# A change to a kernel

A Trainium2 kernel in raw Bass. Each change is traced through the code before it is run; then its result is given, and at the end why.

## The inputs

From the reference program:

~~~python
D_MODEL = 1024
BATCH = 1
SEQ = 256
DEPTH = 2
N_MIXERS = 2
N_SSD = (DEPTH + 1) // 2
N_FOX = DEPTH // 2
EPS = 1e-6
SSD_EXPAND = 2
SSD_D_INNER = SSD_EXPAND * D_MODEL
SSD_HEAD_DIM = 64
SSD_HEADS = SSD_D_INNER // SSD_HEAD_DIM
SSD_GROUPS = 4
SSD_HPG = SSD_HEADS // SSD_GROUPS
SSD_STATE = 128
SSD_CONV = 4
SSD_CHUNK = 128
SSD_CONV_DIM = SSD_D_INNER + 2 * SSD_GROUPS * SSD_STATE
SSD_IN_DIM = SSD_D_INNER + SSD_CONV_DIM + SSD_HEADS
FOX_HEAD_DIM = 64
FOX_HEADS = D_MODEL // FOX_HEAD_DIM
FOX_D = FOX_HEADS * FOX_HEAD_DIM
FOX_IN_DIM = 4 * FOX_D + FOX_HEADS
Q_BLOCK = 128
D_FF = 2816
FFN_CONV = 3
DEPTH_2 = 1
N_META = 16
BLOCK = 128
MLA_HEADS = 8
QK_NOPE = 64
QK_ROPE = 32
V_HEAD = 64
Q_LORA = 256
KV_LORA = 128
ROPE_THETA = 10000.0
MLA_WIDTH = MLA_HEADS * V_HEAD
CONV_CH = 512
CONV_K = 31
CONV_WIDTH = CONV_CH
MIX_WIDTH = MLA_WIDTH + CONV_WIDTH
IN_COLS = 2 * CONV_CH + Q_LORA + KV_LORA + QK_ROPE
N_KEYS = 128
N_EXPERTS = N_KEYS * N_KEYS
PEER_HEADS = 8
def setup_inputs(seed=0):
    out = dict(first_inputs(seed))
    for name, value in second_inputs(seed + 1).items():
        if name != "x":
            out[name + "_2"] = value
    return out
def setup_inputs(seed=0):
    import zlib
    import numpy as np
    out = dict(_drawn_inputs(seed))
    spreads = {}
    factors = {'mix_norm_g': 3.358,
     'ffn_norm_g': 4.5,
     'ssd_conv_b': 3.243,
     'ssd_norm_g': 4.706,
     'fox_q_norm_g': 8.0,
     'fox_k_norm_g': 8.0,
     'ffn_conv_b': 6.569,
     'g_mix_norm_2': 3.02,
     'g_q_2': 5.916,
     'g_kv_2': 3.88,
     'conv_b_2': 3.1,
     'g_conv_ln_2': 13.636,
     'b_conv_ln_2': 13.439,
     'g_out_attn_2': 16.05,
     'g_out_conv_2': 16.586,
     'g_ffn_norm_2': 32.053,
     'g_final_2': 7.969}
    for name, (base, spread) in spreads.items():
        noise = np.random.default_rng([zlib.crc32(name.encode()), seed]).standard_normal(out[name].shape)
        drawn = base * np.exp(spread * noise) if base else spread * noise
        out[name] = __import__('jax').numpy.asarray(drawn.astype(out[name].dtype))
    for name, factor in factors.items():
        out[name] = (out[name] * factor).astype(out[name].dtype)
    return out
~~~

## The kernel

This version passes the check below. Parts that the changes do not touch are left out, as marked.

~~~python
import math
import numpy as np
import concourse.bass as bass
from concourse import mybir
F32 = mybir.dt.float32
F32R = mybir.dt.float32r
BF16 = mybir.dt.bfloat16
U32 = mybir.dt.uint32
I32 = mybir.dt.int32
ACT = mybir.ActivationFunctionType
ALU = mybir.AluOpType
AX = mybir.AxisListType
P = 128
# ... lines 14 to 19 left out
EPS = 1e-6
UNIT = 2048
INNER = 2048
GROUPS = 4
STATE = 128
HEADS = 32
HPG = 8
HD = 64
# ... lines 28 to 41 left out
U_Z = U_XS + 8
U_SOUT = U_Z + 8
U_FFN0 = U_SOUT + 8
FFN_UNITS = FT + FT // 2
U_FQ = U_FFN0 + FFN_UNITS
U_FOUT = U_FQ + 16
# ... lines 48 to 55 left out
RING = 3
GT = 4
GROUPS_OF_TOKENS = SEQ // GT
HALF = UNIT // 2
# ... lines 60 to 96 left out
def build(nc, A, out):
# ... lines 98 to 111 left out
    raw, hi, lo = [], [], []
    ident = sb("ident", [P, P])
    stat = sb("stat", [P, 128])
# ... lines 115 to 150 left out
    rs = sb("rs", [P, 3, 32])
# ... lines 152 to 160 left out
    xdt = sb("xdt", [P, NT, INNER])
    dec = [sb("dec0", [P, HPG, P]), sb("dec1", [P, HPG, P], at=xn_at + 8192)]
    xdst = sb("xdst", [P, HPG, HD], at=xn_at + 12288)
    st_t = sb("st_t", [P, 512], at=xn_at + 14336)
    y_tm = sb("y_tm", [P, NT, INNER])
# ... lines 166 to 262 left out
    ps = nc.alloc_psum_tensor("ps", [P, 8, 512], F32)
    def gate_half(b, part):
        return ps[:, 4 + 2 * b:6 + 2 * b, :].rearrange("p q (t h j) -> p j (q t) h", t=2, h=2)[:, :, :, part]
# ... lines 266 to 283 left out
    def bc(ap, axis, shape):
        return ap.unsqueeze(axis).broadcast_to(shape)
# ... lines 286 to 293 left out
    def sig_v(ins, s):
        signal("v", ins, s)
# ... lines 296 to 302 left out
    def pe_a(pe, s, outs, x=None, ready=None, middle=None):
        xh_, xl_ = x or (xc[:], xcl[:])
        wh, wl = cv3(hi[s][:]), cv3(lo[s][:])
# ... lines 306 to 314 left out
    def pe_b(pe, s, outs, width=256, x=None, ready=None, middle=None):
        wh, wl = cv3(hi[s][:]), cv3(lo[s][:])
# ... lines 317 to 326 left out
    def pe_w(pe, s, bh, bl, first_k, last_k, upper=None):
        wh = hi[s][:].rearrange("p (a b) -> p a b", a=2)
        wl = lo[s][:].rearrange("p (a b) -> p a b", a=2)
        for c in range(KC):
# ... lines 331 to 333 left out
            for kk in range(2):
                m = three(pe, o, wh[:, kk, c * P:(c + 1) * P], wl[:, kk, c * P:(c + 1) * P], bh[:, kk, :], bl[:, kk, :],
                          first_k and kk == 0 and c % 2 == 0, last_k and kk == 1 and c % 2 == 1)
# ... lines 337 to 375 left out
    def rsqrt(v, chain, dst, src, n, x=None, y=None, t=None, eps=None):
        m_, w = dst.shape[0], dst.shape[1]
        if x is None:
            x, y, t = (rs[0:m_, q, 0:w] for q in range(3))
        if eps is not None:
            chain(v.scalar_tensor_tensor(x, src, 1.0 / n, eps, ALU.mult, ALU.add))
        elif src is not None:
            chain(v.tensor_scalar(x, src, 1.0 / n, EPS, ALU.mult, ALU.add))
        chain(v.tensor_scalar(y.bitcast(I32), x.bitcast(I32), -0.5, 1597463007.0, ALU.mult, ALU.add))
        for q in range(3):
            chain(v.tensor_tensor(t, x, y, ALU.mult))
            chain(v.scalar_tensor_tensor(t, t, -0.5, y, ALU.mult, ALU.mult))
            chain(v.scalar_tensor_tensor(dst if q == 2 else y, t, 1.5, y, ALU.add, ALU.mult))
    def dve_low(v, q, k, g, src, xh_, xl_):
        v.wait_ge(x_hi, 4 * k + q + 1)
        for c in (2 * q, 2 * q + 1):
            ins = v.scalar_tensor_tensor(xl_[:, c, :], src(c), cols[:, g + c:g + c + 1] if isinstance(g, int) else g[:, c:c + 1],
                                         xh_[:, c, :].bitcast(F32), ALU.mult, ALU.subtract)
# ... lines 394 to 426 left out
        low(2)
        low(3)
    def dve_rows(v, k):
        v.wait_ge(ssq_mm, k + 1)
        rsqrt(v, chain_v, rrow[:, META:], ps[:, 2, 0:SEQ], D, tmp[0][:, 0:SEQ], ps[:, 2, SEQ:2 * SEQ], tmp[0][:, SEQ:2 * SEQ])
    def dve_cols(v, k):
        v.wait_ge(ssq_mm, k + 1)
        rsqrt(v, chain_v, rc[:, 0:NT], ps[:, 3, 0:NT], D, rs[:, 0, 0:NT], ps[:, 3, 16:18], rs[:, 2, 0:NT])
# ... lines 435 to 462 stand in the diff
        else:
            g = lambda kk: cols[:, gain + 2 * n + kk:gain + 2 * n + kk + 1]
            for kk in range(2):
                ins = v.tensor_scalar(oh[:, n % 2, kk], src[:, kk, :], g(kk), None, ALU.mult)
            chain_v(ins)
            for kk in range(2):
                ins = v.scalar_tensor_tensor(ol[:, n % 2, kk], src[:, kk, :], g(kk), oh[:, n % 2, kk].bitcast(F32), ALU.mult, ALU.subtract)
            sig_v(ins, o_ready)
    def dve_out(v, nv, gain, u0, done0, between=None):
        for n in range(nv):
            if between is not None:
                between(n)
            out_split(v, n, gain, u0, done0)
    def split_hi(act, u, slot, rnd):
        act.wait_ge(raw_in[slot], 16 * rnd)
        act.wait_ge(unit_used, u - 2)
        nc.scalar.activation(hi[slot][:], raw[slot][:], ACT.Copy).then_inc(hi_done, 1)
# ... lines 480 to 487 left out
    cb_mm, xdt_made, row_mm, dec_ready, m_ready, y_mm, yoff_mm = (
        sem(n) for n in ("cb_mm", "xdt_made", "row_mm", "dec_ready", "m_ready", "y_mm", "yoff_mm"))
    xdst_ready, st_mm, st_ready, z_evac, y_added, gated, g_ssq, y_ready = (
        sem(n) for n in ("xdst_ready", "st_mm", "st_ready", "z_evac", "y_added", "gated", "g_ssq", "y_ready"))
# ... lines 492 to 512 left out
    def _(sp):
        def load(slot, src, last):
# ... lines 515 to 517 left out
            sp.dma_start(raw[slot][:], src).then_inc(raw_in[slot], 16)
        def run(u0, name, idx):
            for n, i in enumerate(idx):
                u = u0 + n
# ... lines 522 to 534 left out
        run(U_SOUT, "w_sout", range(8))
        def ffn(l, u0):
            run(u0, f"w_up{l}", range(2))
            with nc.sync.Fori(1, FT // 2) as i:
                parts = [(f"w_up{l}", sp.snap(i * 2)), (f"w_up{l}", sp.snap(i * 2 + 1)), (f"w_down{l}", sp.snap(i - 1))]
                split = [sp.snap(i * 3 + (u0 - 3 + n)) for n in range(3)]
                for n, (name, idx) in enumerate(parts):
                    slot = (u0 + 2 + n) % RING
# ... lines 543 to 545 left out
                    sp.dma_start(raw[slot][:], src).then_inc(raw_in[slot], 16)
            run(u0 + FFN_UNITS - 1, f"w_down{l}", [FT // 2 - 1])
        ffn(0, U_FFN0)
        run(U_FQ, "w_fox", FOX_ORDER)
        run(U_FOUT, "w_fout", range(4))
# ... lines 551 to 555 left out
        def load_half(name, j, q):
            src = A[name][j] if isinstance(j, int) else A[name][bass.ds(j, 1)].rearrange("o p n -> (o p) n")
            sp.dma_start(raw[q // 2][:, (q % 2) * HALF:(q % 2 + 1) * HALF], src).then_inc(e_raw_in[q], 16)
# ... lines 559 to 599 left out
    CORE = [(g, c) for g in range(GROUPS) for c in range(NT)]
    @block.gpsimd
    def _(pool):
        g = nc.gpsimd
        chain = Chain(pool, pool_c)
        chain(g.memset(ident[:], 0.0))
        chain(g.affine_select(ident[:], ident[:], [[-1, P]], ALU.not_equal, 1.0, base=0, channel_multiplier=1))
        chain(g.memset(ones[:], 1.0))
        chain(g.affine_select(tri[:], ones[:], [[1, P]], ALU.is_ge, 0.0, base=0, channel_multiplier=-1))
        chain(g.tensor_copy(identb[:], ident[:]))
        chain(g.memset(negm[:], 0.0))
# ... lines 611 to 617 stand in the diff
                pool.wait_ge(hi_done, u + 1)
                second(u % RING).then_inc(lo_done, 1)
            with nc.gpsimd.Fori(a, b) as i:
                for s in range(RING):
                    pool.wait_ge(hi_done, i * RING + (s + 1))
                    second(s).then_inc(lo_done, 1)
            for u in range(b * RING, last):
                pool.wait_ge(hi_done, u + 1)
                second(u % RING).then_inc(lo_done, 1)
        pool.wait_ge(lo_done, 1)
        def skip(i):
            gr, c = CORE[i]
            cut = slice(gr * 512, (gr + 1) * 512)
            heads = rows[:, ROWS["dskip"] + gr * HPG:ROWS["dskip"] + (gr + 1) * HPG]
            g.tensor_tensor(y_tm[:, c, cut].rearrange("p (a b) -> p a b", a=HPG), x_tm[:, c, cut].rearrange("p (a b) -> p a b", a=HPG),
                            bc(heads, 2, [P, HPG, HD]), ALU.mult).then_inc(skip_made, 1)
# ... lines 634 to 643 left out
        with nc.gpsimd.Fori(0, PAIRS // 2) as i:
            for q in range(4):
                part = slice((q % 2) * HALF, (q % 2 + 1) * HALF)
                pool.wait_ge(e_hi_done, i * 4 + (q + 1))
                g.tensor_tensor(lo[q // 2][:, part], raw[q // 2][:, part], hi[q // 2][:, part].bitcast(F32),
                                ALU.subtract).then_inc(u_lo_done, 1)
# ... lines 650 to 654 left out
    def _(pe):
# ... lines 656 to 663 left out
        def cumsum():
# ... lines 665 to 668 left out
            for c in range(NT):
                for part in range(3):
                    m = pe.matmul(ps[part * HEADS:(part + 1) * HEADS, 5, (c + 1) * P:(c + 2) * P], dtv[:, 1, c, :], tri[:],
                                  start=True, stop=True)
            m.then_inc(acs_mm, 1)
        def xs_turn(v):
# ... lines 675 to 678 left out
            for c in range(NT):
                for f in range(2):
                    m = pe.transpose(ps[:, 2 + v % 2, (c * 2 + f) * P:(c * 2 + f + 1) * P],
                                     xsf[v % 2][:, f, c * P:(c + 1) * P], ident[:])
            m.then_inc(xs_filled, 1)
        def first_unit():
            wh, wl = cv3(hi[0][:]), cv3(lo[0][:])
            for _ in range(WARM):
                pe.matmul(ps[:, 7, 0:P], ones[:], ident[:], start=True, stop=True)
# ... lines 688 to 702 left out
        def ssd():
            pe.wait_ge(consts, 1)
            for u in range(12):
# ... lines 706 to 716 left out
                if u == 3:
                    pe.wait_ge(xbc_silu, 2)
                    for g in range(GROUPS):
                        m = pe.transpose(ps[:, 2, g * P:(g + 1) * P], bct[:, g, 0:P], ident[:])
# ... lines 721 to 730 left out
            def rowbc(i):
# ... lines 732 to 735 left out
                for q in range(2):
                    pe.matmul(ps[:, 4 + q, :], negm[:, T2 - P:], bc(identb[:], 1, [P, 4, P]), start=True, stop=False)
                    for r in range(4 * q, 4 * q + 4):
                        hd = g * HPG + r
                        m = pe.matmul(ps[:, 4 + q, (r % 4) * P:(r % 4 + 1) * P], head_at[0:3 * HEADS, hd:hd + 1].broadcast_to([3 * HEADS, P]),
                                      sum_rows[0:3 * HEADS, c * P:(c + 1) * P], start=False, stop=r % 4 == 3)
                m.then_inc(row_mm, 1)
            def y_diag(i):
                pe.wait_ge(m_ready, i + 1)
                if i >= 1:
                    pe.wait_ge(y_added, i)
# ... lines 747 to 753 stand in the diff
                    pe.matmul(ps[:, 7, :], bct[:, GROUPS + g, P:2 * P], st_t[:], start=True, stop=True).then_inc(yoff_mm, 1)
            def cb(g):
                for c in range(NT):
                    m = pe.matmul(ps[:, 2, c * P:(c + 1) * P], bct[:, g, c * P:(c + 1) * P],
                                  bct[:, GROUPS + g, c * P:(c + 1) * P], start=True, stop=True)
                m.then_inc(cb_mm, 1)
            z_unit(0)
            xs_turn(7)
            for i, (g, c) in enumerate(CORE):
                rowbc(i)
                if i >= 1:
                    y_diag(i - 1)
# ... lines 766 to 772 left out
                if i == 0:
                    pe.wait_ge(xs_evac, 9)
                    pe.wait_ge(xdt_made, 8)
                if c == 0:
                    if g >= 2:
                        pe.wait_ge(y_ready, g - 1)
                    pe.wait_ge(xdst_ready, g + 1)
                    if g >= 1:
# ... lines 781 to 788 stand in the diff
            def up(j, u, par, slot):
                pe.wait_ge(hi_done, u + 1)
                pe.wait_ge(lo_done, u + 1)
                if not isinstance(j, int) or j >= 2:
                    pe.wait_ge(f_read, j + (b - 1))
                first = isinstance(j, int) and j == 0
                pe_a(pe, slot, [ps[:, par, 0:SEQ], ps[:, par, SEQ:2 * SEQ]], ready=4 * k if first else None,
                     middle=(lambda: pe_squares(pe, k, True, False)) if first else None)
            def down(n, half, u, slot, first_k, last_k):
# ... lines 798 to 800 left out
                pair = slice(2 * half, 2 * half + 2)
                if first_k:
                    pe.wait_ge(h_kept, 4 * k)
                pe_w(pe, slot, hdh[:, pair], hdl[:, pair], first_k, last_k)
            def turn(i, half, first_k):
                up(i * 2, i * 3 + (u0 - 1), 0, (u0 + 2) % RING)
                up(i * 2 + 1, i * 3 + u0, 1, u0 % RING)
                down(i - 1, 1 - half, i * 3 + (u0 + 1), (u0 + 1) % RING, first_k, False)
            up(0, u0, 0, u0 % RING)
            up(1, u0 + 1, 1, (u0 + 1) % RING)
# ... lines 811 to 815 left out
            down(FT // 2 - 1, 0, u0 + FFN_UNITS - 1, (u0 + FFN_UNITS - 1) % RING, False, True)
        def fox():
            H = FH
            def turn(n):
# ... lines 820 to 822 left out
                for t in range(NT):
                    pe.transpose(ps[0:DA, b, t * P:(t + 1) * P], fq[:, t, n, :], ident[:])
                for t in range(NT):
                    m = pe.transpose(ps[0:DA, b, (2 + t) * P:(3 + t) * P], fk[:, t, n, :], ident[:])
# ... lines 827 to 838 left out
            def turn_p(n):
# ... lines 840 to 842 left out
                for i in range(3):
                    m = pe.transpose(ps[:, 4, i * P:(i + 1) * P], pr[n % 2][:, i, :], ident[:])
                m.then_inc(pt_filled, 1)
            def values(n):
# ... lines 847 to 851 left out
                o = [ps[:, b, (t * 4 + r) * HD:(t * 4 + r + 1) * HD] for t in range(NT)]
                pt = prt[n % 2]
                val = lambda t: fv[:, t, n * HD:(n + 1) * HD]
# ... lines 855 to 890 left out
            def fill(n):
# ... lines 892 to 894 left out
                for kk in range(2):
                    for t in range(NT):
                        c = (2 * n + kk) * P
                        m = pe.transpose(ps[:, n % 2, (kk * 2 + t) * P:(kk * 2 + t + 1) * P], xn[:, t, c:c + P], ident[:])
                m.then_inc(o_filled, 1)
            def out_unit(n):
                unit_wait(pe, U_FOUT + n)
                pe.wait_ge(o_ready, 8 + n + 1)
                pe_w(pe, (U_FOUT + n) % RING, oh[:, n % 2], ol[:, n % 2], n == 0, n == 3, (o_evac, 4) if n == 0 else None)
# ... lines 904 to 922 left out
        def mla():
# ... lines 924 to 956 left out
            for k in range(2):
                for t in range(NT):
                    m = pe.transpose(ps[:, 2, (k * 2 + t) * P:(k * 2 + t + 1) * P], tmp[1][:, t * 256 + k * P:t * 256 + (k + 1) * P], ident[:])
            m.then_inc(lat_f, 1)
            pe.wait_ge(lat_n, 2)
            pe.transpose(ps[:, 3, 0:META], tmp[2][0:META, 0:P], ident[0:META, 0:META])
            for t in range(NT):
                m = pe.transpose(ps[:, 3, META + t * P:META + (t + 1) * P], tmp[2][:, (1 + t) * P:(2 + t) * P], ident[:])
# ... lines 965 to 979 left out
            for i, (c, m_) in enumerate(toks):
                b0 = 4 + 2 * (i % 2)
                if i == 2:
                    pe.wait_ge(ukv_evac, 1)
                    pe.wait_ge(mqk_ready, 1)
                    for n in range(MH):
                        m = pe.transpose(ps[0:QD, 0, n * META:(n + 1) * META], mk[0:META, 0, n, :], ident[0:META, 0:META])
# ... lines 987 to 1076 left out
            for t in range(NT):
                for c in range(CT):
                    m = pe.transpose(ps[:, t, c * P:(c + 1) * P], ca[:, c, t * P:(t + 1) * P], ident[:])
# ... lines 1080 to 1087 left out
        def routing():
# ... lines 1089 to 1097 left out
            for n in range(NT * PH // 2):
# ... lines 1099 to 1101 left out
                for r in range(2):
                    hd = 2 * q + r
                    m = pe.matmul(ps[:, 2 + n % 2, r * 256:(r + 1) * 256], qp[:, hd, t * P:(t + 1) * P], keys[:, hd, :],
# ... lines 1105 to 1107 left out
            for t in range(NT):
                for c in range(KC):
                    m = pe.transpose(ps[:, 4 + 2 * t + c // 4, (c % 4) * P:(c % 4 + 1) * P], h[:, c, t * P:(t + 1) * P], ident[:])
                    if c % 4 == 3:
                        m.then_inc(ht_filled, 1)
        def experts():
# ... lines 1114 to 1123 left out
            def u_half(m, s, f):
                q = slice(f * HALF, (f + 1) * HALF)
                wh, wl = cv3(hi[s][:, q]), cv3(lo[s][:, q])
# ... lines 1127 to 1137 left out
            def lists():
                pe.wait_ge(lst_in, 1)
                for w, src in enumerate((sif_sel[0], sif_sel[1], tv)):
                    for t in range(NT):
                        c = (w % 2) * SEQ + t * P
                        m = pe.transpose(ps[:, 2 + w // 2, c:c + P], src[:, t].rearrange("p a b -> p (a b)"), ident[:])
# ... lines 1144 to 1167 left out
            def v_pair(m, s, first, last):
                pe.wait_ge(w_ready, m + 1)
                for f in range(2):
                    q = slice(f * HALF, (f + 1) * HALF)
                    pe.wait_ge(e_hi_done, m * 2 + (V_HALF + f + 1))
                    pe.wait_ge(v_lo_done, m * 2 + (f + 1))
                    for t in range(NT):
                        for n in range(2):
                            c = f * HALF + n * 512
                            mm = three(pe, ps[:, 4 + 2 * t + n, :], wgh[s][:, f, t * P:(t + 1) * P], wgl[s][:, f, t * P:(t + 1) * P],
                                       hi[s][:, c:c + 512], lo[s][:, c:c + 512], first and f == 0, last and f == 1)
# ... lines 1179 to 1197 left out
    def _(act):
# ... lines 1199 to 1209 left out
        for u in range(RING):
            act.wait_ge(raw_in[u], 16)
            s.activation(hi[u][:], raw[u][:], ACT.Copy).then_inc(hi_done, 1)
# ... lines 1213 to 1215 left out
        def softplus_neg(e, l, src, ready, n, e_sem, l_sem):
            act.wait_ge(ready, n)
            sig_a(s.activation(e, src, ACT.Exp, scale=-1.0), e_sem)
            act.wait_ge(e_sem, 1)
            sig_a(s.activation(l, e, ACT.Ln, bias=1.0), l_sem)
        def ssd():
# ... lines 1222 to 1225 left out
            for u in range(12):
                if u == 3:
                    softplus_neg(dtv[:, 2], dtv[:, 3], dtv[:, 4], magnitudes, 1, dt_e, dt_ln)
                    act.wait_ge(rows_loaded, 16)
                    sig_a(s.activation(dtv[:, 5, 0, :], rows[:, ROWS["alog"]:ROWS["alog"] + HEADS], ACT.Exp), da_exp)
                if u == 7:
                    act.wait_ge(acs_ready, 1)
                    s.activation(dtv[:, 8, 0, :], dtv[:, 7, 0, :], ACT.Exp)
                    sig_a(s.activation(dtv[:, 9], dtv[:, 6], ACT.Exp), acs_e)
# ... lines 1235 to 1265 left out
            def squares(i):
                g, c = CORE[i]
                act.wait_ge(gated, i + 1)
                sig_a(s.activation(xdst_sq[:], y_tm[:, c, g * 512:(g + 1) * 512], ACT.Square,
                             accum_out=stat[:, 16 + i:17 + i]), g_ssq)
            def exps(i):
                g, c = CORE[i]
                act.wait_ge(row_mm, i + 1)
                if i >= 2:
# ... lines 1275 to 1281 stand in the diff
                act.wait_ge(xdt_made, 2 * g + 2)
                if g >= 1:
                    act.wait_ge(st_mm, g)
                for r in range(HPG):
                    hd = g * HPG + r
                    ins = s.activation(xdst[:, r, :], xdt[:, 0, hd * HD:(hd + 1) * HD], ACT.Copy, scale=dtv[:, 8, 0, hd:hd + 1])
                sig_a(ins, xdst_ready)
            z_out(0)
            for g in range(GROUPS):
                if g == 0:
                    state_input(0)
                exps(2 * g)
                if g >= 1:
                    state_input(g)
                act.wait_ge(st_mm, g + 1)
# ... lines 1297 to 1306 stand in the diff
            squares(6)
            squares(7)
            for n in range(7):
                act.wait_ge(unit_used, U_SOUT + n + 1)
                act_after(act, U_SOUT + n)
        xdst_sq = cbm_sq
        def ffn(l, u0):
            act_norm(act, 1 + 2 * l, COLS[f"ffn{l}"], (U_SOUT + 7, U_FOUT + 3)[l])
# ... lines 1315 to 1318 left out
            def after(u, slot, rnd):
                act.wait_ge(raw_in[slot], rnd * 16)
                act.wait_ge(unit_used, u - (RING - 1))
                s.activation(hi[slot][:], raw[slot][:], ACT.Copy).then_inc(hi_done, 1)
            silu(0)
            act_after(act, u0)
            silu(1)
            act_after(act, u0 + 1)
            with nc.scalar.Fori(1, FT // 2) as i:
                silu(i * 2)
                n = u0 + 2
                after(i * 3 + n, n % RING, i + (n // RING + 1))
                silu(i * 2 + 1)
                n = u0 + 3
                after(i * 3 + n, n % RING, i + (n // RING + 1))
                n = u0 + 4
                after(i * 3 + n, n % RING, i + (n // RING + 1))
        def fox():
# ... lines 1337 to 1347 left out
            def exps(n):
                act.wait_ge(s_max, n + 1)
                b = 2 + n % 2
                pm, n0, n1 = pr[n % 2][:].rearrange("p a b -> p (a b)"), P, 2 * P
                if n >= 2:
                    act.wait_ge(pt_filled, n - 1)
                st = stat[:, 32:32 + 96]
                mx, sm = st[:, 2 * (n % 4):2 * (n % 4) + 2], st[:, 16 + 2 * n:16 + 2 * n + 2]
                s.activation(pm[:, 0:n0], ps[:, b, 0:n0], ACT.Exp, bias=mx[:, 0:1], accum_out=sm[:, 0:1])
                sig_a(s.activation(pm[:, n0:n0 + n1], ps[:, b, n0:n0 + n1], ACT.Exp, bias=mx[:, 1:2],
                             accum_out=sm[:, 1:2]), s_exp)
            for n in range(16):
# ... lines 1360 to 1366 left out
                part = n % 4
                sl = slice(part * 256, (part + 1) * 256)
# ... lines 1369 to 1383 left out
            for n in range(FH):
                exps(n)
                if n + 2 < FH:
                    turned(n + 2)
                for k in range(2 * n, min(2 * n + 2, CONV_K)):
                    c = COLS["cconv"] + k
                    ins = s.activation(diag[:, k, :], ident[:], ACT.Copy, scale=cols[:, c:c + 1])
            ins.then_inc(diag_ready, 1)
            for n in range(3):
                act.wait_ge(unit_used, U_FOUT + n + 1)
                act_after(act, U_FOUT + n)
        def mla():
# ... lines 1396 to 1413 left out
            s.activation(dgm[0:META, :], ident[0:META, 0:META], ACT.Copy, scale=rc[0:META, 2:3])
            for q, r in enumerate((0, 1, 3, 4)):
                ins = s.activation(tmp[0][:, q * P:(q + 1) * P], ident[:], ACT.Copy, scale=rc[:, r:r + 1])
# ... lines 1417 to 1446 left out
            for i in range(3):
# ... lines 1448 to 1457 left out
                sig_a(s.activation(mk[0:m_, i, :, NOPE:QD], bc(kr[0:m_, i, :], 1, [m_, MH, ROPE]), ACT.Copy), ukv_evac)
# ... lines 1459 to 1464 left out
            def exps(n):
                act.wait_ge(s_max, h0 + n + 1)
                if n >= 2:
                    act.wait_ge(pt_filled, h0 + n - 1)
                b, pm, n0, n1 = 2 + n % 2, mp[n % 2], META + P, META + 2 * P
                mx, sm = mst[:, 2 * (n % 4):2 * (n % 4) + 2], mst[:, 16 + 2 * n:16 + 2 * n + 2]
                s.activation(pm[:, 0:n0], ps[:, b, 0:n0], ACT.Exp, bias=mx[:, 0:1], accum_out=sm[:, 0:1])
                sig_a(s.activation(pm[:, n0:n0 + n1], ps[:, b, n0:n0 + n1], ACT.Exp, bias=mx[:, 1:2],
                             accum_out=sm[:, 1:2]), s_exp)
# ... lines 1474 to 1481 left out
            for n in range(MH):
                exps(n)
# ... lines 1484 to 1486 left out
            def squares(half, done):
# ... lines 1488 to 1491 left out
                sig_a(s.activation(stat[:, 8:9], mst[:, 48:49], ACT.Copy), done)
            def highs(n):
# ... lines 1494 to 1496 left out
                for kk in range(2):
                    g = COLS["gout"] + 2 * n + kk
                    ins = s.activation(oh[:, n % 2, kk], ps[:, 2 + n % 2, kk * SEQ:(kk + 1) * SEQ], ACT.Copy, scale=cols[:, g:g + 1])
# ... lines 1500 to 1517 left out
        def expert_split(m, s, f, rnd, used):
# ... lines 1519 to 1522 left out
            nc.scalar.activation(hi[s][:, q], raw[s][:, q], ACT.Copy).then_inc(e_hi_done, 1)
# ... lines 1524 to 1551 left out
        def experts():
# ... lines 1553 to 1585 left out
            sig_a(s.activation(tv[:], tv[:], ACT.Exp), tv_exp)
# ... lines 1587 to 1610 left out
            for t in range(NT):
                act.wait_ge(h_ready, t + 1)
                chain_a(s.activation(ps[:, 2 * t:2 * t + 2, :].rearrange("p a b -> p (a b)"), hf[:, t, :], ACT.Square,
                                     accum_out=stat[:, t:t + 1]))
            sig_a(s.activation(stat[:, 8:9], stat[:, 0:1], ACT.Copy), fin_act)
            act.wait_ge(fin_dve, 1)
            s.activation(fo[:, 0, :], fo[:, 0, :], ACT.Copy, scale=stat[:, 4:5]).then_inc(fin_act, 1)
# ... lines 1618 to 1625 left out
    def _(v):
        chains["v"] = Chain(v, dve_c)
        ch = chain_v
# ... lines 1629 to 1637 left out
        def ssd():
# ... lines 1639 to 1643 left out
            v.tensor_tensor(lo[0][:], raw[0][:], hi[0][:].bitcast(F32), ALU.subtract).then_inc(lo_done, 1)
            v.wait_ge(wdt_loaded, 16)
            ch(v.tensor_copy(wdth[:], wdt[:]))
            sig_v(v.tensor_tensor(wdtl[:], wdt[:], wdth[:].bitcast(F32), ALU.subtract), dt_split)
# ... lines 1648 to 1650 left out
            def dt_first():
# ... lines 1652 to 1657 left out
                sig_v(v.tensor_tensor(dtv[:, 4], dtv[:, 10], dtv[:, 11], ALU.max), magnitudes)
            def dt_finish():
# ... lines 1660 to 1663 left out
                ch(v.scalar_tensor_tensor(dtv[:, 1], dtv[:, 0], -1.0, bc(dtv[:, 5, 0, :], 1, [P, NT, HEADS]), ALU.mult, ALU.mult))
                chain_mark(v, da_ready)
            def acs():
                v.wait_ge(acs_mm, 1)
                ch(v.tensor_copy(dtv[:, 6], ps[:, 5, 0:64].rearrange("p (a b) -> p a b", a=2)))
                ch(v.tensor_tensor(dtv[:, 7, 0, :], ps[:, 5, 64:96], dtv[:, 6, 0, :], ALU.subtract))
                ch(v.tensor_scalar(dtv[:, 10], ps[:, 5, 0:64].rearrange("p (a b) -> p a b", a=2), -1.0, None, ALU.mult))
                three_h = slice(0, 3 * HEADS)
                sums = ps[three_h, 5, P:3 * P]
                second, third = slice(HEADS, 2 * HEADS), slice(2 * HEADS, 3 * HEADS)
# ... lines 1674 to 1677 left out
                ch(v.tensor_tensor(sums, sums, sum_rows[three_h], ALU.subtract))
                ch(v.tensor_copy(sum_rows[second], ps[second, 5, P:3 * P]))
                ch(v.tensor_copy(sum_rows[third], ps[third, 5, P:3 * P]))
                ch(v.tensor_tensor(ps[third, 5, P:3 * P], ps[third, 5, P:3 * P], sum_rows[third], ALU.subtract))
                ch(v.tensor_copy(sum_rows[third], ps[third, 5, P:3 * P]))
                chain_mark(v, acs_ready)
            def make_xdt(n):
                v.wait_ge(xs_evac, n + 2)
                sig_v(v.tensor_tensor(xdt[:, :, n * 256:(n + 1) * 256].rearrange("p t (a b) -> p t a b", a=4),
                                      ps[:, 2 + n % 2, :].rearrange("p (t a b) -> p t a b", t=2, a=4),
                                      dtv[:, 0, :, 4 * n:4 * n + 4].unsqueeze(3).broadcast_to([P, NT, 4, HD]), ALU.mult), xdt_made)
            w0 = COLS["sconv"]
            for u in range(12):
# ... lines 1691 to 1700 left out
                ch(v.tensor_tensor(both, both, bc(rrow[:, META:], 1, [P, 2, SEQ]), ALU.mult))
# ... lines 1702 to 1708 left out
                    for s_ in (1, 2, 3):
                        ins = v.scalar_tensor_tensor(dst[:, s_:SEQ], src[:, 0:SEQ - s_], w(3 - s_), dst[:, s_:SEQ], ALU.mult, ALU.add)
                        if s_ < 3 or f == 0:
                            ch(ins)
                sig_v(ins, xbc_conv)
                if u >= 6:
                    make_xdt(u - 6)
            v.wait_ge(acs_e, 1)
# ... lines 1717 to 1728 stand in the diff
                g, c = CORE[i]
                yg = y_tm[:, c, g * 512:(g + 1) * 512]
                v.wait_ge(y_mm, i + 1)
                v.wait_ge(skip_made, i + 1)
                ch(v.tensor_tensor(yg, yg, ps[:, 6, :], ALU.add))
                if c == 1:
                    v.wait_ge(yoff_mm, g + 1)
                    ch(v.tensor_tensor(tmp[1][:].rearrange("p (a b) -> p a b", a=HPG), ps[:, 7, :].rearrange("p (a b) -> p a b", a=HPG),
                                       bc(dtv[:, 9, 1, hsl(g)], 2, [P, HPG, HD]), ALU.mult))
                    ch(v.tensor_tensor(yg, yg, tmp[1][:], ALU.add))
                chain_mark(v, y_added)
            def gate_group(g):
                v.wait_ge(z_evac, 2 * g + 2)
                for c in range(NT):
                    yg = y_tm[:, c, g * 512:(g + 1) * 512]
                    if g % 2 == 0:
                        sig_v(v.tensor_tensor(yg, yg, sz[c][:], ALU.mult), gated)
                    else:
# ... lines 1747 to 1768 stand in the diff
            dve_norm(v, k_, COLS[f"ffn{l}"], (U_SOUT + 8, U_FOUT + 4)[l])
            dve_acc(v, k_)
            dve_rows(v, k_)
            b = l * FT
            w0 = COLS[f"fconv{l}"]
            def tile(j, par, half, used):
                src, val = ps[:, par, 0:SEQ], ps[:, par, SEQ:2 * SEQ]
# ... lines 1776 to 1781 left out
                v.tensor_tensor(both, both, bc(rrow[:, META:], 1, [P, 2, SEQ]), ALU.mult).then_inc(f_chain, 1)
# ... lines 1783 to 1793 left out
                v.tensor_tensor(hdl[:, at, :], hid, hdh[:, at, :].bitcast(F32), ALU.subtract).then_inc(f_hid, 1)
            tile(0, 0, 0, u0 + 1)
            tile(1, 1, 0, u0 + 2)
            with nc.vector.Fori(0, FT // 4) as q:
                for half in (1, 0):
                    n = 2 - half
                    tile(q * 4 + 2 * n, 0, half, q * 6 + (u0 + 3 * n))
                    tile(q * 4 + 2 * n + 1, 1, half, q * 6 + (u0 + 3 * n + 1))
        def meta_split():
# ... lines 1803 to 1809 left out
            ch(v.tensor_tensor(hmt[:], hm[:], bc(cols[:, g2:g2 + KC], 2, [P, KC, META]), ALU.mult))
            ch(v.tensor_copy(xmh[:], hmt[:]))
            ch(v.tensor_tensor(xml[:], hmt[:], xmh[:].bitcast(F32), ALU.subtract))
        def fox():
            H = FH
            st = stat[:, 32:128]
# ... lines 1816 to 1819 left out
            sig_v(v.tensor_tensor(wfl[:], wf[:], wfh[:].bitcast(F32), ALU.subtract), wf_split)
# ... lines 1821 to 1823 left out
            ch(v.scalar_tensor_tensor(gqk[0:HD], cols[0:HD, gc:gc + 1], HD ** -0.5, cols[0:HD, gc + 1:gc + 2], ALU.mult, ALU.mult))
            ch(v.memset(fq[:, :, :, HD], 1.0))
            ch(v.memset(fk[:, :, :, HD + 1], 1.0))
# ... lines 1827 to 1833 left out
            sig_v(v.scalar_tensor_tensor(fst[:, 5], pair(32), -1.0, fst[:, 0], ALU.mult, ALU.max), magnitudes)
# ... lines 1835 to 1844 left out
            ch(v.scalar_tensor_tensor(fst[:, 2], fst[:, 0], 0.0, l2, ALU.min, ALU.subtract))
            chain_mark(v, cum_in)
            for q in range(8):
                dst, part = (fq, fk)[q // 4], q % 4
                eight = lambda c: ps[:, 4, c:c + 8].rearrange("p (a b) -> p a b", a=2)
                x8, t8, r8 = (rs[:, i, 0:8].rearrange("p (a b) -> p a b", a=2) for i in range(3))
                v.wait_ge(q_squares, q + 1)
                sig_v(v.tensor_reduce(eight(0), ps[:, 2 + q % 2, :].rearrange("p (t a b) -> p t a b", t=2, a=4), AX.X, ALU.add), b_sq)
                ch(v.tensor_scalar(rs[:, 0, 0:8], ps[:, 4, 0:8], 1.0 / HD, EPS, ALU.mult, ALU.add))
                rsqrt(v, ch, ps[:, 4, 32:40], None, HD, rs[:, 0, 0:8], ps[:, 4, 16:24], rs[:, 1, 0:8])
                ch(v.tensor_tensor(r8, eight(32), bc(rc[:, 0:NT], 2, [P, NT, 4]), ALU.mult))
                sig_v(v.tensor_tensor(dst[:, :, 4 * part:4 * part + 4, 0:HD], ps[:, q % 2, :].rearrange("p (t a b) -> p t a b", t=2, a=4),
                                      r8.unsqueeze(3).broadcast_to([P, NT, 4, HD]), ALU.mult), qk_norm)
                if q == 3:
                    v.wait_ge(cum_mm, 1)
                    cum = ps[:, 5, 0:2 * FH].rearrange("p (a b) -> p a b", a=2)
                    ch(v.tensor_copy(fq[:, :, :, HD + 1], cum))
                    ch(v.tensor_scalar(fk[:, :, :, HD], cum, -1.0, None, ALU.mult))
            def maxes(n):
# ... lines 1864 to 1869 left out
                sig_v(v.tensor_reduce(mx[:, 1:2], ps[:, b, n0:n0 + n1], AX.X, ALU.max, negate=True), s_max)
            def turned(n):
# ... lines 1872 to 1874 left out
                sig_v(v.tensor_copy(prt[n % 2][:].rearrange("p a b -> p (a b)"), ps[:, 4, 0:384]), pt_evac)
            def outs(q):
# ... lines 1877 to 1880 left out
                for t in range(NT):
                    o = xn[:, t, q * 256:(q + 1) * 256]
                    ins = v.tensor_tensor(o.rearrange("p (a b) -> p a b", a=4), ps[:, b, t * 256:(t + 1) * 256].rearrange("p (a b) -> p a b", a=4),
                                          sm.rearrange("p (a b) -> p b a", b=2)[:, t, :].unsqueeze(2).broadcast_to([P, 4, HD]), ALU.mult)
                sig_v(ins, o_evac)
                for t in range(NT):
                    o = xn[:, t, q * 256:(q + 1) * 256]
                    ins = v.tensor_tensor(o, o, fg[:, t, q * 256:(q + 1) * 256], ALU.mult)
                sig_v(ins, o_gated)
            maxes(0)
            for n in range(H):
                if n + 1 < H:
                    maxes(n + 1)
                turned(n)
                if n % 4 == 1 and n >= 5:
# ... lines 1896 to 1906 stand in the diff
            x5, t5 = rs[:, 0, 0:5], rs[:, 2, 0:5]
            ch(v.memset(x5, 1.0))
            v.wait_ge(ssq_mm, 5)
            for t in range(NT):
                ch(v.tensor_scalar(x5[:, 3 + t:4 + t], ps[:, 2 + t, 0:1], 1.0 / D, EPS, ALU.mult, ALU.add))
            for t in range(NT):
                ch(v.tensor_scalar(t5[:, t:t + 1], ps[:, 2 + t, 0:1], EPS / D, EPS * EPS, ALU.mult, ALU.add))
            for t in range(NT):
                ch(v.scalar_tensor_tensor(x5[:, t:t + 1], ps[:, 2 + t, 1:2], 1.0 / D, t5[:, t:t + 1], ALU.mult, ALU.add))
            ch(v.tensor_scalar(x5[0:META, 2:3], ps[0:META, 3, 8:9], 1.0 / D, EPS, ALU.mult, ALU.add))
            rsqrt(v, ch, rc[:, 0:5], None, D, x5, ps[:, 3, 16:21], t5)
            chain_mark(v, rc_ready)
            x6, t6 = rs[:, 0, 0:5], rs[:, 2, 0:5]
# ... lines 1920 to 1924 left out
            ch(v.memset(e5, EPS))
# ... lines 1926 to 1929 left out
            rsqrt(v, ch, mst[:, 40:45], None, P, x6, ps[:, 3, 300:305], t6)
# ... lines 1931 to 1951 left out
            def conv_gate(n):
# ... lines 1953 to 1955 left out
                sig_v(v.tensor_tensor(two, two, bc(rrow[:], 1, [P, 2, T2]), ALU.mult), c_scaled)
                v.wait_ge(c_sig, n + 1)
                sig_v(v.tensor_tensor(hc[:, n, HCW - T2:], tmp[3][:, 0:T2], ps[:, b, 0:T2], ALU.mult), c_read)
            conv_gate(0)
            conv_gate(1)
            def rotate(x1, x2, scale, cosv, sinv, t1, t3, o1, o2):
# ... lines 1962 to 1965 left out
                ch(v.tensor_tensor(o1, x1, t1, ALU.subtract))
# ... lines 1967 to 1977 left out
            ch(v.tensor_tensor(cqt[:], ps[:, 2, :].rearrange("p (a b) -> p a b", a=2), bc(cols[:, g0:g0 + 2], 2, [P, 2, SEQ]), ALU.mult))
# ... lines 1979 to 1986 left out
            for t in range(NT):
# ... lines 1988 to 1991 left out
                cosv, sinv = (bc(ps[:, 0, 384 + (2 + 2 * t + q) * 16:384 + (3 + 2 * t + q) * 16], 1, [P, MH, 16]) for q in range(2))
# ... lines 1993 to 1996 left out
                ch(v.tensor_tensor(x1, t0, t1, ALU.subtract))
# ... lines 1998 to 2002 left out
            def maxes(n):
# ... lines 2004 to 2009 left out
                sig_v(v.tensor_reduce(mx[:, 1:2], ps[:, b, n0:n0 + n1], AX.X, ALU.max, negate=True), s_max)
            def outs(q):
# ... lines 2012 to 2014 left out
                for t in range(NT):
                    o = mix[:, t, q * 256:(q + 1) * 256]
                    ins = v.tensor_tensor(o.rearrange("p (a b) -> p a b", a=4), ps[:, 6 + q, t * 256:(t + 1) * 256].rearrange("p (a b) -> p a b", a=4),
                                          sm.rearrange("p (a b) -> p b a", b=2)[:, t, :].unsqueeze(2).broadcast_to([P, 4, HD]), ALU.mult)
# ... lines 2019 to 2027 left out
            ch(v.memset(a2, EPS))
# ... lines 2029 to 2036 left out
            rsqrt(v, ch, mst[:, 48:50], mst[:, 48:50], 512, rs[:, 0, 0:2], ps[:, 0, 0:2], rs[:, 2, 0:2], a2)
# ... lines 2038 to 2040 left out
            sig_v(ins, mix_a)
# ... lines 2042 to 2045 left out
            def lows(n):
                v.wait_ge(oh_ready, n + 1)
                for kk in range(2):
                    g = COLS["gout"] + 2 * n + kk
                    ins = v.scalar_tensor_tensor(ol[:, n % 2, kk], ps[:, 2 + n % 2, kk * SEQ:(kk + 1) * SEQ], cols[:, g:g + 1],
                                                 oh[:, n % 2, kk].bitcast(F32), ALU.mult, ALU.subtract)
                sig_v(ins, o_ready)
            lows(0)
            lows(1)
            ag = stat[:, 28:32].rearrange("p (a b) -> p a b", a=2)
            for t in range(NT):
                v.wait_ge(ct_mm, t + 1)
                bn = stat[:, 16 + 6 * t:22 + 6 * t]
                ch(v.bn_stats(bn, ps[:, t, :]))
                ch(v.bn_aggr(ag[:, t, :], bn))
            r = stat[:, 32:34]
            l2 = ps[:, 3, 8:10]
            ch(v.memset(l2, EPS))
            rsqrt(v, ch, r, ag[:, :, 1], 1, rs[:, 0, 0:2], ps[:, 3, 0:2], rs[:, 2, 0:2], l2)
            for t in range(NT):
                m = ps[:, t, :]
                ch(v.scalar_tensor_tensor(m, m, ag[:, t, 0:1], RH("lng", 512), ALU.subtract, ALU.mult))
                sig_v(v.scalar_tensor_tensor(m, m, r[:, t:t + 1], RH("lnb", 512), ALU.mult, ALU.add), ln_ready)
            c2 = ps[:, 2, 8:10]
            ch(v.memset(c2, EPS))
            v.wait_ge(mix_c_ssq, 1)
            rsqrt(v, ch, mst[:, 50:52], mst[:, 50:52], 512, rs[:, 0, 0:2], ps[:, 2, 0:2], rs[:, 2, 0:2], c2)
            for t in range(NT):
                ins = v.tensor_scalar(mix[:, t, 512:1024], ps[:, t, :], mst[:, 50 + t:51 + t], None, ALU.mult)
            sig_v(ins, mix_c)
            lows(2)
            lows(3)
        def routing():
# ... lines 2079 to 2090 left out
            for q in range(4):
                v.wait_ge(x_hi, 24 + q + 1)
                v.wait_ge(x_scaled, q + 1)
                for c in (2 * q, 2 * q + 1):
                    ins = v.tensor_tensor(xcl[:, c, :], new_h(c), xc[:, c, :].bitcast(F32), ALU.subtract)
# ... lines 2096 to 2147 left out
        def experts():
# ... lines 2149 to 2180 left out
            def second(m, s, f):
                q = slice(f * HALF, (f + 1) * HALF)
                v.wait_ge(e_hi_done, m * 2 + (V_HALF + f + 1))
                v.tensor_tensor(lo[s][:, q], raw[s][:, q], hi[s][:, q].bitcast(F32), ALU.subtract).then_inc(v_lo_done, 1)
            def weigh(m, s, loads, used):
# ... lines 2186 to 2193 left out
                v.tensor_tensor(wgl[s][:], act_in[s][:], wgh[s][:].bitcast(F32), ALU.subtract).then_inc(w_ready, 1)
# ... lines 2195 to 2293 left out
~~~

## The check

Each version is built for the chip and then run in the instruction-level simulator with its race detector on. The run must end, and the outputs must be finite and agree with the reference within bounds. A version can fail by a data race, a semaphore race, a deadlock, NaN or inf, wrong values, a read of memory that it has not written, or a refusal by the build. The simulator fills memory that was never written with NaN and refuses most reads of bytes that still belong to an earlier tile.

## Change 1, to the kernel above

~~~diff
--- before.py
+++ after.py
@@ -435,28 +435,31 @@
         chain_mark(v, rc_ready)
     def chain_mark(v, s):
         sig_v(v.memset(stat[:, 127:128], 0.0), s)
-    def pe_out(pe, src, nv, u0, done0):
+    def pe_out(pe, src, nv, u0, done0, between):
         def fill(n):
+            if n == 0:
+                pe.wait_ge(st_ready, GROUPS)
             pe.wait_ge(y_ready, 1 if n == 0 else max(3, n // 2 + 1))
             if n >= 2:
                 pe.wait_ge(o_ready, done0 + n - 1)
             for kk in range(2):
                 for t in range(NT):
                     c = (2 * n + kk) * P
-                    m = pe.transpose(ps[:, 2 + n % 2, (kk * 2 + t) * P:(kk * 2 + t + 1) * P], src[:, t, c:c + P], ident[:])
+                    m = pe.transpose(ps[:, 3 - n % 2, (kk * 2 + t) * P:(kk * 2 + t + 1) * P], src[:, t, c:c + P], ident[:])
             m.then_inc(o_filled, 1)
         fill(0)
+        between()
         for n in range(nv):
             if n + 1 < nv:
                 fill(n + 1)
             unit_wait(pe, u0 + n)
             pe.wait_ge(o_ready, done0 + n + 1)
             pe_w(pe, (u0 + n) % RING, oh[:, n % 2], ol[:, n % 2], n == 0, n == nv - 1, (y_added, 8) if n == 0 else None)
-    def out_split(v, n, gain, u0, done0, bank=2):
+    def out_split(v, n, gain, u0, done0, banks=(3, 2)):
         v.wait_ge(o_filled, done0 + n + 1)
         if n >= 2:
             v.wait_ge(unit_used, u0 + n - 1)
-        src = ps[:, bank + n % 2, :].rearrange("p (a b) -> p a b", a=2)
+        src = ps[:, banks[n % 2], :].rearrange("p (a b) -> p a b", a=2)
         if gain is None:
             chain_v(v.tensor_copy(oh[:, n % 2], src))
             sig_v(v.tensor_tensor(ol[:, n % 2], src, oh[:, n % 2].bitcast(F32), ALU.subtract), o_ready)
@@ -611,7 +614,9 @@
         chain(g.affine_select(negm[:, T2 - P:], negm[:, T2 - P:], [[-1, P]], ALU.is_ge, -1e30, base=0, channel_multiplier=1))
         g.iota(iota[:], [[1, P]], base=0, channel_multiplier=0, allow_small_or_imprecise_dtypes=True).then_inc(consts, 1)
         def second(slot):
-            return g.tensor_tensor(lo[slot][:], raw[slot][:], hi[slot][:].bitcast(F32), ALU.subtract)
+            for part in (slice(0, HALF), slice(HALF, UNIT)):
+                ins = g.tensor_tensor(lo[slot][:, part], raw[slot][:, part], hi[slot][:, part].bitcast(F32), ALU.subtract)
+            return ins
         def lows(first, last):
             a, b = -(-first // RING), last // RING
             for u in range(first, a * RING):
@@ -747,7 +752,7 @@
                 g, c = CORE[i]
                 for r in range(HPG):
                     hd = g * HPG + r
-                    m = pe.matmul(ps[:, 6, r * HD:(r + 1) * HD], dec[i % 2][:, r, :], xdt[:, c, hd * HD:(hd + 1) * HD], start=True, stop=True)
+                    m = pe.matmul(ps[:, 6, r * HD:(r + 1) * HD], dec[1 - i % 2][:, r, :], xdt[:, c, hd * HD:(hd + 1) * HD], start=True, stop=True)
                 m.then_inc(y_mm, 1)
                 if c == 1:
                     pe.wait_ge(st_ready, g + 1)
@@ -781,8 +786,7 @@
                         pe.wait_ge(st_ready, g)
                     pe.matmul(ps[:, 3, :], b_tm[:, g, :], xdst[:].rearrange("p a b -> p (a b)"),
                               start=True, stop=True).then_inc(st_mm, 1)
-            y_diag(7)
-            pe_out(pe, y_tm, 8, U_SOUT, 0)
+            pe_out(pe, y_tm, 8, U_SOUT, 0, lambda: y_diag(7))
         def ffn(l, u0):
             b = l * FT
             k = 1 + 2 * l
@@ -1275,7 +1279,7 @@
                     act.wait_ge(y_mm, i - 1)
                 for r in range(HPG):
                     hd = g * HPG + r
-                    ins = s.activation(dec[i % 2][:, r, :], ps[:, 4 + r // 4, (r % 4) * P:(r % 4 + 1) * P], ACT.Exp,
+                    ins = s.activation(dec[1 - i % 2][:, r, :], ps[:, 4 + r // 4, (r % 4) * P:(r % 4 + 1) * P], ACT.Exp,
                                        bias=dtv[:, 10, c, hd:hd + 1])
                 sig_a(ins, dec_ready)
             def state_input(g):
@@ -1297,10 +1301,10 @@
                 if g >= 1:
                     act.wait_ge(yoff_mm, g)
                 sig_a(s.activation(st_t[:], ps[:, 3, :], ACT.Copy), st_ready)
+                exps(2 * g + 1)
                 if g >= 1:
                     squares(2 * g - 2)
                     squares(2 * g - 1)
-                exps(2 * g + 1)
                 z_out(2 * g + 1)
                 if g < GROUPS - 1:
                     z_out(2 * g + 2)
@@ -1717,12 +1721,13 @@
             make_xdt(6)
             make_xdt(7)
             def scale_group(g, bank):
+                r, y, eps = (ps[:, bank, 256 + 8 * i:258 + 8 * i] for i in range(3))
+                ch(v.memset(eps, EPS))
                 v.wait_ge(g_ssq, 2 * g + 2)
-                r = stat[:, 24 + 2 * g:26 + 2 * g]
-                rsqrt(v, ch, r, stat[:, 16 + 2 * g:18 + 2 * g], 512, rs[:, 0, 0:2], ps[:, bank, 0:2], rs[:, 2, 0:2])
+                rsqrt(v, ch, r, stat[:, 16 + 2 * g:18 + 2 * g], 512, rs[:, 0, 0:2], y, rs[:, 2, 0:2], eps)
                 for c in range(NT):
                     yg = y_tm[:, c, g * 512:(g + 1) * 512]
-                    ins = v.tensor_scalar(yg, yg, r[:, c:c + 1], None, ALU.mult)
+                    ins = v.tensor_tensor(yg, yg, r[:, c:c + 1].broadcast_to([P, 512]), ALU.mult)
                 sig_v(ins, y_ready)
             hsl = lambda g: slice(g * HPG, (g + 1) * HPG)
             def add_y(i):
@@ -1747,22 +1752,23 @@
                         ch(v.tensor_tensor(yg[:, 0:256], yg[:, 0:256], first_half(g, c), ALU.mult))
                         sig_v(v.tensor_tensor(yg[:, 256:512], yg[:, 256:512], sz[c][:, 256:512], ALU.mult), gated)
             def gate_and_scale(n):
+                if n == 1:
+                    add_y(2 * GROUPS - 1)
                 if n == 2:
-                    add_y(2 * GROUPS - 1)
                     gate_group(GROUPS - 1)
-                if n == 3:
+                if n == 4:
                     scale_group(GROUPS - 1, 0)
             for i, (g, c) in enumerate(CORE):
                 if i >= 1:
                     add_y(i - 1)
                 v.wait_ge(dec_ready, i + 1)
                 v.wait_ge(cb_mm, g + 1)
-                sig_v(v.tensor_tensor(dec[i % 2][:], dec[i % 2][:], bc(ps[:, 2, c * P:(c + 1) * P], 1, [P, HPG, P]), ALU.mult), m_ready)
+                sig_v(v.tensor_tensor(dec[1 - i % 2][:], dec[1 - i % 2][:], bc(ps[:, 2, c * P:(c + 1) * P], 1, [P, HPG, P]), ALU.mult), m_ready)
                 if g >= 1 and c == 0:
                     gate_group(g - 1)
                 if g >= 1 and c == 1:
                     v.wait_ge(st_ready, g + 1)
-                    scale_group(g - 1, 3)
+                    scale_group(g - 1, 3 if g < GROUPS - 1 else 2)
             dve_out(v, 8, COLS["snorm"], U_SOUT, 0, gate_and_scale)
         def ffn(l, u0):
             k_ = 1 + 2 * l
@@ -1896,11 +1902,11 @@
                     outs(n // 4 - 1)
                 if n == 3:
                     meta_split()
-            out_split(v, 0, None, U_FOUT, 8, 0)
-            out_split(v, 1, None, U_FOUT, 8, 0)
+            out_split(v, 0, None, U_FOUT, 8, (0, 1))
+            out_split(v, 1, None, U_FOUT, 8, (0, 1))
             outs(3)
-            out_split(v, 2, None, U_FOUT, 8, 0)
-            out_split(v, 3, None, U_FOUT, 8, 0)
+            out_split(v, 2, None, U_FOUT, 8, (0, 1))
+            out_split(v, 3, None, U_FOUT, 8, (0, 1))
         def mla():
             dve_norm(v, 4, gmix, U_FFN1 + FFN_UNITS, xh[:, :, META:], xl[:, :, META:])
             ch(v.memset(hc[:, :, 0:HCW - T2], 0.0))
~~~

### Trace

1. Hunks in order.
 - a) `pe_out` gains `between`; `fill(0)` waits `st_ready >= GROUPS`; the transposes go to bank `3 - n % 2`.
 - b) `out_split` takes `banks=(3, 2)`.
 - c) Pool's `second` becomes two half-slot subtracts, and only the last is returned.
 - d), e), h) `dec[i % 2]` becomes `dec[1 - i % 2]` on PE, ACT and DVE.
 - f) `y_diag(7)` moves behind `fill(0)`, as `between`.
 - g) On ACT, `exps(2g+1)` goes before the two `squares`.
 - i) `scale_group` puts r, y and eps in PSUM columns 256, 264 and 272, and scales with `tensor_tensor`.
 - j) `add_y(7)` moves to n == 1, and `scale_group(3, 0)` moves to n == 4.
 - k) `scale_group(2)` uses bank 2.
 - l) The four fox calls pass `(0, 1)`.

2. Bank pairing. `fill(0)` writes 3, `fill(1)` writes 2, `fill(6)` writes 3, `fill(7)` writes 2. `banks[n % 2]` reads 3, 2, 3, 2. For fox, `(0, 1)[n % 2]` equals the old `0 + n % 2`, and fox's own `fill` writes `ps[:, n % 2, ...]`. The printed callers agree. Reuse: `fill(2)` overwrites bank 3 after `o_ready >= 1`, signalled by `out_split(0)`'s last read.

3. Is bank 3 free at `fill(0)`? Its users in the core loop are the state matmuls, the ACT copy to `st_t`, and the DVE scratch of `scale_group`. The last copy signals `st_ready` 4, which `fill(0)` awaits. DVE scratch in bank 3 occurs at i=3 (group 0) and i=5 (group 1). PE's state matmul for g=3 already waited `y_ready >= 2`, so both are over. Group 2, called at i=7 with g=3, takes bank 2. Closed by `pe.wait_ge(st_ready, GROUPS)` and `y_ready, g - 1`.

4. Is bank 2 free at i=7 and at `fill(1)`? cb occupies columns 0 to 255 and the scratch sits at 256 to 273. DVE waited `cb_mm >= 4`, and no cb of a later group exists. DVE itself is the reader of cb at i=7, earlier on its FIFO queue. PE next writes bank 2 in `fill(1)`, which waits `max(3, 1) = 3` on `y_ready`; the third signal is on `scale_group(2)`'s last multiply, which also reads r there. No overlap of engines in the bank on the printed lines. The z units' banks are left out.

5. `scale_group` operands. The Trainium skill's PSUM page allows a VectorE instruction one PSUM tensor input. x: `src` is `stat` in SBUF, eps in PSUM. Newton steps: x or t in `rs` (SBUF), y in PSUM; the last step has t, y and output r in PSUM, one PSUM input. The multiply has `yg` in SBUF and r in PSUM. All writes are 4-byte. r is [P, 2], so `r[:, c:c + 1].broadcast_to([P, 512])` matches `yg`. The eps memset is chained, and rsqrt's final chain covers r. Does the memset before the `g_ssq` wait hit a busy bank? In bank 3, `v.wait_ge(st_ready, g + 1)` precedes the call; in bank 2 step 4 applies. The value is unchanged: src/512 + EPS.

6. Bank 0 at n == 4. `gate_group(3)` at n == 2 waited `z_evac >= 8`. The ffn's `up(0)` writes bank 0 only after `pe_w` for n=7, which waits `o_ready` 8, later on DVE than the scratch. Fine.

7. dec parity. Are all three engines consistent? exps(0) writes dec[1], DVE multiplies dec[1], y_diag(0) reads dec[1]; i=1 uses dec[0]; i=7 uses dec[0]. Reuse is still two apart: exps(i) waits `y_mm >= i - 1`, which is y_diag(i-2). New exposure: dec[1], at xn_at+8192 to 12288, is now first written at i=0 rather than i=1. exps(0) follows `row_mm` 1, issued after `xs_turn(7)` on PE, where matmuls complete in program order. The neighbouring `xdst` at +12288 is written by `state_input(0)` even earlier. Earlier tenants of that region are in lines left out; on the printed lines nothing after `xs_turn(7)` reads there.

8. Does an early `out_split(0)` damage something y_diag(7) still reads? o_filled 1 may now arrive before y_diag(7) has finished. It writes `oh[:, 0]` and `ol[:, 0]`; y_diag(7) reads dec[0], `xdt`, `bct` and `st_t`. The address of oh and ol is left out. If they lie over dec[1] and over xdst with `st_t`, sizes 4096 each: oh covers dec[1], last read by y_diag(6), and DVE waited `y_mm >= 7` in add_y(6). `ol[:, 0]` covers xdst, last read by the state matmul before `st_ready` 4. `ol[:, 1]` covers `st_t`, written in out_split(1), after add_y(7), which waits `yoff_mm >= 4`. Even that overlap closes, owing to the parity swap and to n == 1.

9. Deadlock on the tail. PE: fill(0) needs y_ready 1 and st_ready 4, both available during the core loop. y_diag(7) needs m_ready 8 and y_added 7, both from DVE at i=7 before or without out_split. fill(1) needs y_ready 3: scale_group(2), needing g_ssq 6, so squares(4) and (5). DVE: out_split(0) needs o_filled 1; add_y(7) needs y_mm 8, given before fill(1). `pe_w` for n=0 needs o_ready 1, and its upper part y_added 8, now given at n == 1. Banks 4 and 5 of `pe_w`, if those are its lower outputs, are covered by y_diag(7)'s `m_ready` 8, issued before it.

10. Later trips. n=2 on DVE: gate_group(3) gives gated 7 and 8, ACT runs squares(6) and (7), then the `unit_used` loop. n=4: scale_group(3) waits g_ssq 8, which depends only on n=2 work. fill(6), issued in PE trip n=5, waits `max(3, 4) = 4` on y_ready; scale_group(3) precedes out_split(4), so the signal comes. fill(4) and fill(5) need only 3. out_split(3) waits unit_used U_SOUT+2, units 0 and 1 only. No cycle.

11. ACT reorder. exps(2g+1) waits `row_mm` 2g+2 and `y_mm` 2g. PE's trip 2g+1 starts with rowbc, whose waits are partly left out; y_diag(2g-1) is in trip 2g. For g=1: exps(3) needs row_mm 4 and y_mm 2, then squares(0) and (1) need gated 2 from DVE i=2. DVE at i=3 needs dec_ready 4 before scale_group(0), and only then g_ssq 2; the new order matches that sequence. PE's wait y_ready 1 at i=4 needs squares(0) and (1), whose predecessor exps(3) needs only PE trip 3. For g=3: exps(7) needs row_mm 8, then squares(4) and (5). No cycle appears.

12. Pool halves. HALF is 1024, so the slices tile the 2048 slot. The increment on the second half must imply the first: each Q7 is strict FIFO per the Trainium skill's TensorE page, and completion needs all eight cores, so second done implies first done. The halves are independent, hence the warning on stale cross-core reads does not apply. One increment per unit remains, so `lo_done` counts hold.

13. Weighing. The riskiest new access is out_split(0) and (1) writing oh and ol beside y_diag(7); `v.wait_ge(yoff_mm, g + 1)` in add_y(7), now before out_split(1), closes it for the `st_t` overlap supposed there. Residual doubt lies in hidden addresses and in dec[1]'s earlier first write. Nothing printed fails, so the forecast is a pass.

Verdict before the run: it passes the check (chance of passing: 85 in 100).

### Result

The version passed the check. It also gave the right result on a Trainium2 chip.

## Why change 1 passed

A near version failed with a data race:

~~~text
PsumBankConflict: PSUM bank conflict (core 0): PE WRITE(ps) and the earlier DVE READ(ps) both use PSUM bank 2, partitions 0-31, and nothing orders them: the earlier instruction is DVE instruction #208 and engine PE is only synchronized with DVE instructions through #194.
Prior Instruction I-10005 : DVE TensorTensor out=[dt.float32@y_tm_95_set+2048:[[4096, 128], [1, 512]]] in=[dt.float32@y_tm_95_set+2048:[[4096, 128], [1, 512]], dt.float32@ps_set+1281:[[4096, 128], [0, 512]]] op=AluOpType.mult  update:S[y_ready]++1
[cut]
~~~

From that version to this one:

~~~diff
--- before.py
+++ after.py
@@ -753,5 +753,5 @@
                 for r in range(HPG):
                     hd = g * HPG + r
-                    m = pe.matmul(ps[:, 6, r * HD:(r + 1) * HD], dec[i % 2][:, r, :], xdt[:, c, hd * HD:(hd + 1) * HD], start=True, stop=True)
+                    m = pe.matmul(ps[:, 6, r * HD:(r + 1) * HD], dec[1 - i % 2][:, r, :], xdt[:, c, hd * HD:(hd + 1) * HD], start=True, stop=True)
                 m.then_inc(y_mm, 1)
                 if c == 1:
@@ -1280,5 +1280,5 @@
                 for r in range(HPG):
                     hd = g * HPG + r
-                    ins = s.activation(dec[i % 2][:, r, :], ps[:, 4 + r // 4, (r % 4) * P:(r % 4 + 1) * P], ACT.Exp,
+                    ins = s.activation(dec[1 - i % 2][:, r, :], ps[:, 4 + r // 4, (r % 4) * P:(r % 4 + 1) * P], ACT.Exp,
                                        bias=dtv[:, 10, c, hd:hd + 1])
                 sig_a(ins, dec_ready)
@@ -1764,10 +1764,10 @@
                 v.wait_ge(dec_ready, i + 1)
                 v.wait_ge(cb_mm, g + 1)
-                sig_v(v.tensor_tensor(dec[i % 2][:], dec[i % 2][:], bc(ps[:, 2, c * P:(c + 1) * P], 1, [P, HPG, P]), ALU.mult), m_ready)
+                sig_v(v.tensor_tensor(dec[1 - i % 2][:], dec[1 - i % 2][:], bc(ps[:, 2, c * P:(c + 1) * P], 1, [P, HPG, P]), ALU.mult), m_ready)
                 if g >= 1 and c == 0:
                     gate_group(g - 1)
                 if g >= 1 and c == 1:
                     v.wait_ge(st_ready, g + 1)
-                    scale_group(g - 1, 2)
+                    scale_group(g - 1, 3 if g < GROUPS - 1 else 2)
             dve_out(v, 8, COLS["snorm"], U_SOUT, 0, gate_and_scale)
         def ffn(l, u0):
~~~

The likeliest break is PSUM bank 2 or 3: `scale_group` now keeps y, r and eps in PSUM, and its last multiply reads r there. The line that keeps it right is `scale_group(g - 1, 3 if g < GROUPS - 1 else 2)`.

Groups 0 and 1 use bank 3. The next PE writes there are the state matmuls for g=2 and g=3, behind `pe.wait_ge(y_ready, g - 1)`, that is 1 and 2, and `y_ready` is signalled on the multiply itself. Group 2 uses bank 2, whose next printed PE write is `fill(1)`, behind `max(3, n // 2 + 1)` = 3.

The near version had `scale_group(g - 1, 2)`. Its message names a DVE read at `ps_set+1281` = 1024 + 256 + 1 (bank 2, r for c=1) and `y_tm_95_set+2048` (c=1, g=0), so `scale_group(0, 2)`. The PE write is not identified; likely it is a later group's `cb(g)`, whose call is left out. The rule comes from the message and the PSUM page: TensorE writing and VectorE reading one bank and quadrant must be ordered.

The original kernel used bank 3 for groups 0 to 2 and bank 0 for group 3, and kept r in `stat`. The near diff's dec parity edit is not shown to matter (not run separately).

The trace in hindsight. Steps 3 and 4 decided it: they close bank 3 by `y_ready, g - 1` and bank 2 by `fill(1)`'s wait for 3. The near diff changes neither wait; in the near version group 0's read lay in bank 2, where neither wait stood before the reported PE write. Step 13 ranks "out_split(0) and (1) writing oh and ol" as riskiest, although the near run showed the bank choice failing first. Step 8 rests on guessed addresses and sizes for oh and ol, step 9 on guessed lower banks, step 7 on unseen earlier tenants, and steps 4 and 6 on unseen z-unit banks. The pass shows that no checked race or wrong value arises from these; it does not confirm the supposed overlap.

To carry over. When a VectorE result moves from SBUF into a PSUM bank that PE also writes, find the next PE write to that bank for each group and check that its wait covers the last VectorE read, not only the scratch use.
